# A change to a kernel

A Trainium2 kernel in Tile. Each change is traced through the code before it is run; then its result is given, and at the end why.

## The inputs

From the reference program:

~~~python
D_MODEL = 1024
BATCH = 1
SEQ = 1024
DEPTH = 2
CONV_WIDTH_MIX = D_MODEL // 2
CONV_GROUPS = 8
CONV_K = 3
DIFF_HEADS = 4
DIFF_HEAD_DIM = 64
DIFF_WIDTH = DIFF_HEADS * 2 * DIFF_HEAD_DIM
IN_WIDTH = 3 * CONV_WIDTH_MIX + 3 * DIFF_WIDTH
SPLITS = [CONV_WIDTH_MIX, 2 * CONV_WIDTH_MIX, 3 * CONV_WIDTH_MIX,
          3 * CONV_WIDTH_MIX + DIFF_WIDTH, 3 * CONV_WIDTH_MIX + 2 * DIFF_WIDTH]
Q_BLOCK = 128
ROPE_THETA = 10000.0
SUBLN_EPS = 1e-5
RWKV_HEAD = 64
RWKV_HEADS = D_MODEL // RWKV_HEAD
LORA_DECAY = 64
LORA_AAA = 64
LORA_MV = 32
LORA_GATE = 160
GN_EPS = 64e-5
D_FF = 2816
FFN_CONV_K = 3
DN_ALPHA = (2 * DEPTH) ** 0.25
DN_BETA = (8 * DEPTH) ** -0.25
LN_EPS = 1e-5
N_EVEN = (DEPTH + 1) // 2
N_ODD = DEPTH // 2
kernel_name = 'hybrid_shortconv_diffattn_rwkv7_deepnorm'
~~~

The reference program's inputs, by name, type and shape:

~~~text
x: float32 [1, 1024, 1024]
ev_w_in: float32 [1, 1024, 3072]
ev_conv_w: float32 [1, 3, 512]
ev_lam_q1: float32 [1, 64]
ev_lam_k1: float32 [1, 64]
ev_lam_q2: float32 [1, 64]
ev_lam_k2: float32 [1, 64]
ev_subln_g: float32 [1, 128]
ev_w_out: float32 [1, 1024, 1024]
rw_mix: float32 [1, 6, 1024]
rw_w_r: float32 [1, 1024, 1024]
rw_w_k: float32 [1, 1024, 1024]
rw_w_v: float32 [1, 1024, 1024]
rw_w_o: float32 [1, 1024, 1024]
rw_w0: float32 [1, 1024]
rw_w1: float32 [1, 1024, 64]
rw_w2: float32 [1, 64, 1024]
rw_a0: float32 [1, 1024]
rw_a1: float32 [1, 1024, 64]
rw_a2: float32 [1, 64, 1024]
rw_g1: float32 [1, 1024, 160]
rw_g2: float32 [1, 160, 1024]
rw_k_k: float32 [1, 1024]
rw_k_a: float32 [1, 1024]
rw_r_k: float32 [1, 16, 64]
rw_gn_g: float32 [1, 1024]
rw_gn_b: float32 [1, 1024]
rw_v0: float32 [0, 1024]
rw_v1: float32 [0, 1024, 32]
rw_v2: float32 [0, 32, 1024]
ffn_w_up: float32 [2, 1024, 5632]
ffn_conv_w: float32 [2, 3, 5632]
ffn_conv_b: float32 [2, 5632]
ffn_w_down: float32 [2, 2816, 1024]
ln1_g: float32 [2, 1024]
ln1_b: float32 [2, 1024]
ln2_g: float32 [2, 1024]
ln2_b: float32 [2, 1024]
~~~

## The kernel

This version passes the check below. Parts that the changes do not touch are left out, as marked.

~~~python
import itertools
import math
from contextlib import ExitStack
import numpy as np
import concourse.bass as bass
import concourse.tile as tile
from concourse import mybir
from concourse._compat import with_exitstack
F32 = mybir.dt.float32
F32R = mybir.dt.float32r
AF = mybir.ActivationFunctionType
ALU = mybir.AluOpType
AX = mybir.AxisListType
P = 128
T = 1024
D = 1024
KT = D // P
FF = 2816
NC = FF // P
ALPHA = 4.0 ** 0.25
LN_EPS = 1e-5
GN_EPS = 64e-5
SUB_EPS = 1e-5
LAM_INIT = 0.8 - 0.6 * math.exp(-0.0)
DECAY_C = math.exp(-0.5)
NEG = -1.0e30
AHEAD = 1500
_cols = {}
_n = 0
for _name, _w in (
    ("conv", 12), ("subg", 1),
    ("f0w", 132), ("f0b", 44), ("f1w", 132), ("f1b", 44),
    ("mix", 48), ("w0", 8), ("a0", 8), ("kk", 8), ("ka", 8), ("rk", 8), ("gng", 8), ("gnb", 8),
# ... lines 34 to 37 left out
NPAR = _n
class Kern:
    def __init__(self, ctx, tc, ins, out):
        self.ctx, self.tc, self.nc = ctx, tc, tc.nc
        self.ins, self.out = ins, out
        nc = self.nc
        self.uid = 0
        self.pu = ctx.enter_context(tc.tile_pool(name="pu", bufs=40))
        self.pw = ctx.enter_context(tc.tile_pool(name="pw", bufs=6))
        self.pr = ctx.enter_context(tc.tile_pool(name="pr", bufs=2))
        self.ph = ctx.enter_context(tc.tile_pool(name="ph", bufs=2))
        self.ps = ctx.enter_context(tc.tile_pool(name="ps", bufs=4))
        self.pc = ctx.enter_context(tc.tile_pool(name="pc", bufs=1))
        self.pA = ctx.enter_context(tc.tile_pool(name="pA", bufs=2, space=bass.MemoryType.PSUM))
        self.pB = ctx.enter_context(tc.tile_pool(name="pB", bufs=4, space=bass.MemoryType.PSUM))
        self.pd = ctx.enter_context(tc.tile_pool(name="pd", bufs=1, space=bass.MemoryType.DRAM))
        self.par = self.pc.tile([P, NPAR], F32, name="par")
        nc.sync.dma_start(self.par, ins["par"])
        self.ident = self.pc.tile([P, P], F32, name="ident")
        nc.sync.dma_start(self.ident, ins["ident"])
        self.mhalf = self.pc.tile([P, 16], F32, name="mhalf")
        nc.vector.memset(self.mhalf, -0.5)
    def nm(self, s):
        self.uid += 1
        return f"{s}_{self.uid}"
    def U(self, s="u", dt=F32, shape=(P, 1024)):
        return self.pu.tile(list(shape), dt, tag="u", name=self.nm(s))
    def W(self, s="w", dt=F32R):
        return self.pw.tile([P, 1024], dt, tag="w", name=self.nm(s))
    def RAW(self, s="raw"):
        return self.pr.tile([P, 1024], F32, tag="raw", name=self.nm(s))
    def H(self, s="h"):
        return self.ph.tile([P, 512], F32, tag="h", name=self.nm(s))
    def S(self, w, s="s", tag=None, bufs=None):
        kw = {"bufs": bufs} if bufs else {}
        return self.ps.tile([P, w], F32, tag=tag or f"s{w}", name=self.nm(s), **kw)
    def A(self, s="psA"):
        return self.pA.tile([P, 1024], F32, tag="A", name=self.nm(s))
    def B(self, s="psB"):
        return self.pB.tile([P, 512], F32, tag="B", name=self.nm(s))
    def pc_(self, name, i=0):
        o, w = _cols[name]
        return self.par[:, o + i:o + i + 1]
    def split(self, raw, hi, lo):
        self.nc.scalar.copy(hi, raw)
        self.nc.vector.tensor_sub(lo, raw, hi.bitcast(F32))
    def load_split(self, src, alloc, s="w"):
        raw = self.RAW()
        self.nc.sync.dma_start(raw, src)
        hi, lo = alloc(s + "h", F32R), alloc(s + "l", F32R)
        self.split(raw, hi, lo)
        return hi, lo
    def load_split2(self, src, alloc, s="w", eng=None):
        raw = self.U(s + "r")
        self.nc.sync.dma_start(raw, src)
        hi, lo = alloc(s + "h", F32R), alloc(s + "l", F32R)
        if eng is None:
            self.nc.scalar.copy(hi, raw)
        else:
            eng.tensor_copy(hi, raw)
        self.nc.vector.tensor_sub(lo, raw, hi.bitcast(F32))
        return hi, lo
    def mm3(self, ps, ah, al, bh, bl, first, last):
        nc = self.nc
        nc.tensor.matmul(ps, ah, bh, start=first, stop=False)
        nc.tensor.matmul(ps, ah, bl, start=False, stop=False)
        nc.tensor.matmul(ps, al, bh, start=False, stop=last)
    def split_half(self, src, s="x"):
        t = self.U(s, F32R)
        self.nc.scalar.copy(t[:, :512], src)
        self.nc.vector.tensor_sub(t[:, 512:], src, t[:, :512].bitcast(F32))
        return t
    def col_tile(self, ps, wh, wl, xs, h):
        for kt in range(KT):
            ks = slice(kt * P, kt * P + P)
            x = xs[h][kt]
            self.mm3(ps, wh[:, ks], wl[:, ks], x[:, :512], x[:, 512:], kt == 0, kt == KT - 1)
    def ln_stats(self, r):
        nc = self.nc
        st = self.S(12, "bst")
        for j in range(2):
            nc.vector.bn_stats(st[:, j * 6:j * 6 + 6], r[:, j * 512:j * 512 + 512])
        mv = self.S(2, "mv")
        nc.vector.bn_aggr(mv, st)
        rs = self.S(1, "rstd")
        nc.gpsimd.tensor_scalar(rs, mv[:, 1:2], 1.0, LN_EPS, ALU.mult, ALU.add)
        nc.gpsimd.tensor_tensor(rs, rs, self.mhalf[:, 0:1], op=ALU.pow)
        return mv, rs
    def ln_norm(self, r):
        mv, rs = self.ln_stats(r)
        self.nc.vector.tensor_scalar(r, r, mv[:, 0:1], rs, ALU.subtract, ALU.mult)
        return r
    def bc_row(self, src_row, scale=None):
        t = self.U("bc")
        self.nc.sync.dma_start(t, src_row.broadcast_to([P, D]))
        if scale is not None:
            self.nc.gpsimd.tensor_scalar(t, t, scale, 0.0, ALU.mult, ALU.add)
        return t
    def ln_affine(self, dst, z, gbc, bbc, eng):
        eng.tensor_tensor(dst, z, gbc, op=ALU.mult)
        eng.tensor_tensor(dst, dst, bbc, op=ALU.add)
    def to_channels(self, zs, half, gname, bname, xs=None, xf=None):
        nc = self.nc
        hs = slice(half * 512, half * 512 + 512)
        for kt in range(KT):
            ps = self.B("tp")
            for j in range(4):
                nc.tensor.transpose(ps[:, j * P:j * P + P], zs[j][:, kt * P:kt * P + P], self.ident)
            dst = xf[kt][:, hs] if xf is not None else self.H("xfull")
            nc.scalar.activation(dst, ps, AF.Identity, bias=self.pc_(bname, kt), scale=self.pc_(gname, kt))
            if xs is not None:
                x = self.U("x", F32R)
                nc.vector.tensor_copy(x[:, :512], dst)
                nc.vector.tensor_sub(x[:, 512:], dst, x[:, :512].bitcast(F32))
                xs[half].append(x)
    def ffn(self, l, xs, acc, tail):
        nc = self.nc
        wup, wdn = self.ins["wup"], self.ins["wdn"]
        groups = [list(range(2 * i, 2 * i + 2)) for i in range(9)] + [[18, 19, 20, 21]]
        bname, wname = f"f{l}b", f"f{l}w"
        for gi, grp in enumerate(groups):
# ... lines 159 to 181 left out
            for t in range(8):
# ... lines 183 to 189 left out
                if last:
                    tail(t, acc[t])
    def make_tail(self, gi, bi, row, mode):
        nc = self.nc
        res = {"acc": [], "z": []}
        def tail(t, r):
            if t == 0:
                res["g"], res["b"] = (self.bc_row(x, None if mode == "out" else ALPHA) for x in row)
            z = self.ln_norm(r)
            if mode == "out":
                o = self.U("o")
                self.ln_affine(o, z, res["g"], res["b"], nc.vector if t >= 5 else nc.gpsimd)
                nc.sync.dma_start(self.out[t * P:t * P + P, :], o)
                return
            if t == 0:
                if mode == "hl":
                    res["xs"] = [[], []]
                else:
                    res["xf"] = [self.U("xf") for _ in range(KT)]
            res["z"].append(z)
            an = self.U("acc")
            self.ln_affine(an, z, res["g"], res["b"], nc.gpsimd)
            if mode == "f32":
                nc.sync.dma_start(res["spill"][t], an)
            else:
                res["acc"].append(an)
            if t % 4 == 3:
                zs = res["z"][t - 3:t + 1]
                self.to_channels(zs, t // 4, gi, bi, res.get("xs"), res.get("xf"))
        return tail, res
    def out_proj(self, w, yhl, resid, tail, in_w=(0, 1, 2), eng=None):
        nc = self.nc
        ws = []
        for kt in range(KT):
            ws.append(self.load_split2(w[kt], self.W if kt in in_w else self.U, "wo", eng))
            yield
        for t in range(8):
            for dh in range(2):
                ds_ = slice(dh * 512, dh * 512 + 512)
                ps = self.B("op")
                for kt in range(KT):
                    yh, yl = yhl(kt, t)
                    if dh == 0 and kt == 4:
                        r = self.U("res")
                        nc.sync.dma_start(r, resid[t])
                    self.mm3(ps, yh, yl, ws[kt][0][:, ds_], ws[kt][1][:, ds_], kt == 0, kt == KT - 1)
                    if kt % 4 == 3:
                        if kt == KT - 1:
                            tail(t, r, dh, ps)
                        yield
    def mixer0(self):
        nc, ins = self.nc, self.ins
        xs = [[], []]
        for kt in range(KT):
            raw = self.RAW()
            nc.sync.dma_start(raw, ins["xT"][kt])
            for h in range(2):
                xs[h].append(self.split_half(raw[:, h * 512:h * 512 + 512]))
        cosT = self.U("cos")
        sinT = self.U("sin")
        mneg = self.pc.tile([P, P], F32, tag="sq", name="mneg")
        ones = self.pc.tile([P, 1], F32, name="ones")
# ... lines 252 to 255 left out
        subg = self.pc.tile([P, 1], F32, name="subg")
        nc.gpsimd.tensor_scalar(subg, self.pc_("subg"), 1.0 - LAM_INIT, 0.0, ALU.mult, ALU.add)
        lamt = self.H("lam")
        lamv = lamt[:, 0:256].rearrange("p (a b) -> p a b", b=64)
        nc.sync.dma_start(lamv, ins["lam"].broadcast_to([P, 4, 64]))
        lam = self.pc.tile([P, 4], F32, name="lam")
        lp = lamt[:, 256:384].rearrange("p (a b) -> p a b", b=64)
        nc.vector.tensor_mul(lp[:, 0, :], lamv[:, 0, :], lamv[:, 1, :])
        nc.vector.tensor_mul(lp[:, 1, :], lamv[:, 2, :], lamv[:, 3, :])
        nc.vector.tensor_reduce(lam[:, 0:2], lp, axis=AX.X, op=ALU.add)
        nc.scalar.activation(lam[:, 0:2], lam[:, 0:2], AF.Exp)
        nc.vector.tensor_sub(lam[:, 2:3], lam[:, 0:1], lam[:, 1:2])
        nc.vector.tensor_scalar(lam[:, 3:4], lam[:, 2:3], 1.0, LAM_INIT, ALU.mult, ALU.add)
        win = ins["win"]
        qk = {}
        vt = {}
        ya, yb = [None] * 4, [None] * 4
        def proj_half(w, h):
            ps = self.B("pj")
            self.col_tile(ps, w[0], w[1], xs, h)
            return ps
        def qk_unit(hd, which):
            w = self.load_split(win[12 + which * 4 + hd], self.W, "wq")
            f, rot = self.U("qf"), self.U("qr")
            for h in range(2):
                ps = proj_half(w, h)
                nc.scalar.activation(f[:, h * 512:h * 512 + 512], ps, AF.Copy, scale=0.125 if which == 0 else 1.0)
                yield
            for b in range(2):
                nc.sync.dma_start(rot[b * 64:b * 64 + 32, :], f[b * 64 + 32:b * 64 + 64, :])
                nc.sync.dma_start(rot[b * 64 + 32:b * 64 + 64, :], f[b * 64:b * 64 + 32, :])
            nc.vector.tensor_mul(f, f, cosT)
            nc.vector.tensor_mul(rot, rot, sinT)
            nc.vector.tensor_add(f, f, rot)
            hi, lo = self.U("qh", F32R), self.U("ql", F32R)
            self.split(f, hi, lo)
            qk[hd, which] = (hi, lo)
            yield
        def v_unit(hd):
            w = self.load_split(win[20 + hd], self.W, "wv")
            f = self.U("vf")
            for h in range(2):
                ps = proj_half(w, h)
                nc.scalar.copy(f[:, h * 512:h * 512 + 512], ps)
                yield
            hi, lo = self.U("vh", F32R), self.U("vl", F32R)
            for h in range(2):
                ps = self.B("vt")
                for j in range(4):
                    t = h * 4 + j
                    nc.tensor.transpose(ps[:, j * P:j * P + P], f[:, t * P:t * P + P], self.ident)
                hs = slice(h * 512, h * 512 + 512)
                nc.scalar.copy(hi[:, hs], ps)
                nc.vector.tensor_sub(lo[:, hs], ps, hi[:, hs].bitcast(F32))
            vt[hd] = (hi, lo)
            yield
        def conv_unit(ct):
            w = self.load_split(win[4 + ct], self.W, "wc")
            c = self.U("cc")
            for h in range(2):
                ps = proj_half(w, h)
                nc.scalar.copy(c[:, h * 512:h * 512 + 512], ps)
                yield
            w = self.load_split(win[8 + ct], self.W, "wc")
            u = self.U("cu")
            for h in range(2):
                ps = proj_half(w, h)
                hs = slice(h * 512, h * 512 + 512)
                nc.vector.tensor_mul(u[:, hs], ps, c[:, hs])
                yield
            nc.scalar.activation(c, u, AF.Identity, scale=self.pc_("conv", 8 + ct))
            nc.vector.scalar_tensor_tensor(c[:, 1:], u[:, :T - 1], self.pc_("conv", 4 + ct), c[:, 1:], ALU.mult, ALU.add)
            nc.vector.scalar_tensor_tensor(c[:, 2:], u[:, :T - 2], self.pc_("conv", ct), c[:, 2:], ALU.mult, ALU.add)
            w = self.load_split(win[ct], self.W, "wc")
            for h in range(2):
                ps = proj_half(w, h)
                hs = slice(h * 512, h * 512 + 512)
                nc.vector.tensor_mul(c[:, hs], ps, c[:, hs])
                yield
            ya[ct] = c
        def softmax_tile(hd, i, ats, sub):
            L = (i + 1) * P
            qh, ql = qk[hd, 0]
            kh, kl = qk[hd, 1]
            zz = self.S(2, "zz")
            pm = []
            for m in range(2):
                ms = slice(m * 64, m * 64 + 64)
                qs = slice(i * P, i * P + P)
                ps = self.A("sc")
                for c0 in range(0, L, 512):
                    cs = slice(c0, min(c0 + 512, L))
                    self.mm3(ps[:, cs], qh[ms, qs], ql[ms, qs], kh[ms, cs], kl[ms, cs], True, True)
                nc.vector.tensor_add(ps[:, i * P:L], ps[:, i * P:L], mneg)
                mx = self.S(1, "mx")
                nc.vector.tensor_reduce(mx, ps[:, :L], axis=AX.X, op=ALU.max, negate=True)
                p = self.U("p")
                nc.scalar.activation(p[:, :L], ps[:, :L], AF.Exp, bias=mx, accum_out=zz[:, m:m + 1])
                pm.append(p)
            rz = self.S(2, "rz")
            nc.vector.reciprocal(rz, zz)
            nc.vector.tensor_mul(rz[:, 1:2], rz[:, 1:2], lam[:, 3:4])
            nc.vector.tensor_scalar(pm[1][:, :L], pm[1][:, :L], rz[:, 1:2], None, ALU.mult)
            nc.vector.scalar_tensor_tensor(pm[0][:, :L], pm[0][:, :L], rz[:, 0:1], pm[1][:, :L], ALU.mult, ALU.subtract)
            for g in range((i + 4) // 4):
                n = min(4, i + 1 - g * 4)
                ps = self.B("at")
                for j in range(n):
                    nc.tensor.transpose(ps[:, j * P:j * P + P], pm[0][:, (g * 4 + j) * P:(g * 4 + j + 1) * P], self.ident)
                psv = ps.rearrange("p (j q) -> p j q", q=P)[:, :n, :]
                hv = ats[0][g].rearrange("p (j q) -> p j q", q=256)[:, :n, sub * P:sub * P + P]
                lv = ats[1][g].rearrange("p (j q) -> p j q", q=256)[:, :n, sub * P:sub * P + P]
                nc.scalar.copy(hv, psv)
                nc.vector.tensor_sub(lv, psv, hv.bitcast(F32))
        def attention(hd, pump):
            ot = self.U("ot")
            yb[hd] = ot
            for qp in range(4):
                ng = (2 * qp + 1) // 4 + 1
                ats = ([self.U("ath", F32R) for _ in range(ng)], [self.U("atl", F32R) for _ in range(ng)])
                for sub in range(2):
                    softmax_tile(hd, 2 * qp + sub, ats, sub)
                    pump()
                vh, vl = vt[hd]
                ps = self.B("oT")
                nj = 2 * qp + 2
                for j in range(nj):
                    o = 0 if j < nj - 1 else P
                    js = slice(j * P, j * P + P)
                    g, b = j // 4, (j % 4) * 256
                    self.mm3(ps[:, o:256], vh[:, js], vl[:, js], ats[0][g][:, b + o:b + 256], ats[1][g][:, b + o:b + 256], j == 0, j == nj - 1)
                nc.scalar.copy(ot[:, qp * 256:qp * 256 + 256], ps[:, :256])
            sq = self.U("sq")
            nc.scalar.activation(sq, ot, AF.Square)
            ps = self.B("ss")
            for t in range(8):
                nc.tensor.matmul(ps[:, t:t + 1], sq[:, t * P:t * P + P], ones, start=True, stop=True)
            rs = self.S(8, "rs")
            nc.vector.tensor_scalar(rs, ps[:, :8], 1.0 / P, SUB_EPS, ALU.mult, ALU.add)
            nc.gpsimd.tensor_tensor(rs, rs, self.mhalf[:, :8], op=ALU.pow)
            for h in range(2):
                ps = self.B("rb")
                for j in range(4):
                    t = h * 4 + j
                    nc.tensor.transpose(ps[:, j * P:j * P + P], rs[:, t:t + 1].broadcast_to([P, P]), self.ident)
                hs = slice(h * 512, h * 512 + 512)
                nc.vector.scalar_tensor_tensor(ot[:, hs], ot[:, hs], subg, ps, ALU.mult, ALU.mult)
        def seq(*gens):
            for g in gens:
                yield from g
        def run_all(g):
            for _ in g:
                pass
        run_all(seq(qk_unit(0, 0), qk_unit(0, 1), v_unit(0)))
        for hd in range(4):
            if hd < 3:
                fill = seq(qk_unit(hd + 1, 0), qk_unit(hd + 1, 1), v_unit(hd + 1), conv_unit(hd))
            else:
                fill = seq(conv_unit(3))
            attention(hd, lambda: (next(fill, None), next(fill, None)))
            run_all(fill)
        return self.token_operand(ya + yb)
    def token_operand(self, fs):
        ys = [[self.split_half(f[:, h * 512:h * 512 + 512], "y") for f in fs] for h in range(2)]
        def get(kt, t):
            y, o = ys[t // 4][kt], (t % 4) * P
            return y[:, o:o + P], y[:, 512 + o:512 + o + P]
        return get
    def rwkv(self, xf, then):
        nc, ins = self.nc, self.ins
        pc, pd = self.pc, self.pd
        par = self.par
        mixo = _cols["mix"][0]
        der = pc.tile([P, 80], F32, name="der")
# ... lines 430 to 436 left out
        ind = pc.tile([P, 2], F32, name="ind")
        nc.sync.dma_start(ind, ins["ind"])
        blk = pc.tile([P, P], F32, tag="sq", name="blk")
        nc.sync.dma_start(blk, ins["blk"])
        msk = pc.tile([P, P], F32, name="msk")
        nc.sync.dma_start(msk, ins["msk"])
        gc = pc.tile([P, 2, 2, 2, 16], F32, name="gc")
        gateS = [pd.tile([4, P, T], F32, name=f"gateS{i}") for i in range(2)]
        rTS = [pd.tile([P, T], F32, name=f"rTS{i}") for i in range(8)]
        boS = [pd.tile([P, T], F32, name=f"boS{i}") for i in range(8)]
        xfS = [pd.tile([P, T], F32, name=f"xfS{i}") for i in range(8)]
        for kt in range(KT):
            nc.sync.dma_start(xfS[kt], xf[kt])
        bvS = [pd.tile([4, P, T], F32, name=f"bvS{i}") for i in range(2)]
        vS = [pd.tile([8, P, 512], F32, name=f"vS{i}") for i in range(2)]
        aS, rS = ([pd.tile([4, P, T], F32, name=f"{n}S{i}") for i in range(2)] for n in "ar")
        bkS = [pd.tile([4, P, 2 * T], F32, name=f"bkS{i}") for i in range(2)]
        def variant(i, kt, x=None, h=None, eng=None):
            xm = self.U("xm")
            x = xf[kt] if x is None else x
            o, n = (0, T) if h is None else (h * 512, 512)
            nc.scalar.activation(xm[:, :n], x[:, o:o + n], AF.Identity, scale=onem(i * 8 + kt))
            f = 0 if o else 1
            (eng or nc.vector).scalar_tensor_tensor(xm[:, f:n], x[:, o + f - 1:o + n - 1], self.pc_("mix", i * 8 + kt), xm[:, f:n], ALU.mult, ALU.add)
            return xm
        def ahead(items, make, n=2):
            made = []
            for j in range(len(items) + n):
                if j < len(items):
                    made.append(make(items[j]))
                if j >= n:
                    yield items[j - n], made[j - n]
        def split2(src):
            t = self.U("xv", F32R)
            nc.vector.tensor_copy(t[:, :512], src)
            nc.vector.tensor_sub(t[:, 512:], src, t[:, :512].bitcast(F32))
            return t
        def spread(i, src=None):
            xs = [[], []]
            def make(kt):
                x = None
                if src is not None:
                    x = self.U("xf")
                    nc.sync.dma_start(x, src[kt])
                return variant(i, kt, x)
# ... lines 482 to 503 left out
        gfS = [pd.tile([P, T], F32, name=f"gfS{i}") for i in range(2)]
# ... lines 505 to 522 left out
        def project(xs, w, evac, by_half=False):
# ... lines 524 to 542 left out
            for ct in range(2, 8):
# ... lines 544 to 552 left out
                yield
        def drain(gen, n=1000):
            for _ in range(n):
                try:
                    next(gen)
                except StopIteration as e:
                    return e.value
        def r_evac(ct, ps):
            f = self.U("rT")
            nc.scalar.copy(f, ps)
            nc.sync.dma_start(rTS[ct], f)
        xs = [[], []]
# ... lines 565 to 567 left out
        lo = loras()
        kops = spread(2)
        for j, _ in enumerate(project(xs, ins["wr"], r_evac, True)):
# ... lines 571 to 602 left out
        def lora2_w(j, lo_first):
            raw = self.RAW()
            nc.sync.dma_start(raw, ins["lo2"][j])
            st, tmp = self.U("l2s", F32R), self.U("l2t", F32R)
            hi, lo = (slice(64, 128), slice(0, 64)) if lo_first else (slice(0, 64), slice(64, 128))
            nc.scalar.copy(tmp, raw)
            nc.scalar.copy(st[hi, :], raw[hi, :])
            nc.vector.tensor_sub(st[lo, :], raw[lo, :], tmp[lo, :].bitcast(F32))
            return st
# ... lines 612 to 617 left out
        half = lambda h: slice(h * 64, h * 64 + 64)
        def lora2(st, rows, hi, cs):
            pss = []
            for h in range(2):
                hs = slice(h * 512, h * 512 + 512)
                ps = self.B("l2")
                nc.tensor.matmul(ps, st[:, cs], hi[:, hs], start=True, stop=False)
                nc.tensor.matmul(ps, st[rows, cs], hid[rows, hs], start=False, stop=True)
                pss.append(ps)
            return pss
# ... lines 628 to 685 left out
        def k_step(ct, psk):
            if ct == 7:
                xv.append(drain(spread(3, xfS)))
            if parts:
                drain(parts[-1])
            parts.append(k_evac(ct, psk))
            drain(parts[-1], 1)
        for j, _ in enumerate(project(kops, ins["wk"], k_step)):
# ... lines 694 to 697 left out
        def load_bv(ct):
            bvs[ct] = self.U("bv")
            nc.sync.dma_start(bvs[ct], boS[ct])
# ... lines 701 to 722 left out
        ST = pc.tile([P, 2, 256], F32, name="ST")
        nc.gpsimd.memset(ST, 0.0)
        YS = [[pd.tile([P, 1024], F32, name=f"YS{q}_{i}") for i in range(2)] for q in range(4)]
        mbc = [msk[:, j * 64:j * 64 + 64].rearrange("p (o b t) -> p o b t", o=1, b=1).broadcast_to([P, 2, 4, 64]) for j in range(2)]
        Z = [self.W("z", F32) for _ in range(2)]
        for z in Z:
            nc.gpsimd.memset(z, 0.0)
        turn = [0]
        def chunk_operands(q, g, s, a):
            bk, z = self.W("bk", F32), Z[turn[0]]
            turn[0] = 1 - turn[0]
            nc.sync.dma_start(bk.rearrange("p (i c) -> p i c", i=2), bkS[g][2 * s:2 * s + 2, :, q * 512:q * 512 + 512].rearrange("i p c -> p i c"))
            zv = z.rearrange("p (i h c) -> p i h c", i=2, h=2)
            for hd in range(2):
                nc.sync.dma_start(zv[half(hd), :, hd, :], (aS, rS)[a][g][2 * s:2 * s + 2, half(hd), q * 256:q * 256 + 256].rearrange("i p c -> p i c"))
            return bk, z.rearrange("p (i h c t) -> p i h c t", i=2, h=2, t=64)
        def chunk_products(bk, zv, i):
            ps = self.B("am")
            for c in range(4):
                nc.tensor.matmul(ps[:, c * P:c * P + P].rearrange("p (h t) -> p h t", h=2), bk[:, i * 512 + c * P:i * 512 + c * P + P], zv[:, i, :, c, :], start=True, stop=True)
            return ps.rearrange("p (c h t) -> p h c t", c=4, h=2)
        def prepare1(q, g, u):
            XS = []
            tD = pd.tile([2, 32, 32, 32], F32, name=self.nm("tD"))
# ... lines 747 to 759 left out
            G = self.U("G")
# ... lines 761 to 764 left out
            R = self.W("R", F32)
# ... lines 766 to 780 left out
            tT = pd.tile([2, 32, 16, 2, 32], F32, name=self.nm("tT"))
            tU = pd.tile([32, 32, 32], F32, name=self.nm("tU"))
# ... lines 783 to 787 left out
        def prepare3(q, g, u):
            AR, BKT = [], []
# ... lines 790 to 805 left out
        def prepare2(q, g, u):
            XS, tT, tU = u["XS"], u["tT"], u["tU"]
            TT = self.U("TT")
# ... lines 809 to 836 left out
            XV = []
            RB = self.U("rb")
# ... lines 839 to 850 left out
        def chunks(work, pump):
# ... lines 852 to 880 left out
            with hot():
                for q, g, u, c, ps, po in at:
# ... lines 883 to 890 left out
                    if c < 3:
                        for s in range(2):
                            F = half(s)
# ... lines 894 to 903 left out
        def finish(q, g, O):
# ... lines 905 to 911 left out
            Y = self.W("Y", F32)
# ... lines 913 to 939 left out
        U_ = [{} for _ in range(n_u)]
        none = iter(())
        p1, p2, p3 = ((lambda i, f=f: f(*units[i], U_[i]) if i < n_u else none) for f in (prepare1, prepare2, prepare3))
        def chain(*gens):
            for gen in gens:
                yield from gen
        pre = chain(p1(0), p1(1), p3(0), p2(0), p1(2))
        vgen = project(xv[0], ins["wv"], v_evac)
        gen = gates()
        for ct in range(8):
# ... lines 950 to 957 left out
        hl = {}
        def take(q, g):
            if (q, g) not in hl:
                hl[q, g] = self.load_split2(YS[q][g], self.U, "yh")
            return hl[q, g]
        def get(kt, t):
            h, l = take(t // 2, kt // 4)
            o = (kt % 4) * 256 + (t % 2) * P
            return h[:, o:o + P], l[:, o:o + P]
        after = then(get)
        tail = none
# ... lines 969 to 972 left out
        for i in range(n_u + 1):
            g1, g2, g3, tl = p1(i + 3), p2(i + 1), p3(i + 1), tail
            count = [0]
            def pump():
                p = count[0]
                count[0] += 1
                if p in (0, 2, 3, 4):
                    drain(g2, 1)
                if p in (5, 6, 7, 8):
                    drain(g3, 1)
                drain(g1, 1)
                drain(gen, 1)
                if p in (0, 2, 4, 5, 7):
                    drain(tl, 1)
                if (i, p) in early:
                    take(early[i, p], 0)
                    take(early[i, p], 1)
                drain(after, steps.get((i, p), 0))
# ... lines 991 to 997 left out
        for _ in range(5):
# ... lines 999 to 1002 left out
def build(tc, ins, out, stop=None):
    with ExitStack() as ctx:
        k = Kern(ctx, tc, ins, out)
        nc = k.nc
        def res_tail(alpha, tail):
            def f(t, r, dh, ps):
                ds_ = slice(dh * 512, dh * 512 + 512)
                nc.vector.scalar_tensor_tensor(r[:, ds_], r[:, ds_], alpha, ps, ALU.mult, ALU.add)
                if dh == 1:
                    tail(t, r)
            return f
        y0 = k.mixer0()
        tail, r0 = k.make_tail("l0g", "l0b", (ins["lng"][0:1, :], ins["lnb"][0:1, :]), "hl")
        x = ins["x"]
        for _ in k.out_proj(ins["wout"], y0, [x[t * P:t * P + P, :] for t in range(8)], res_tail(ALPHA, tail)):
            pass
# ... lines 1019 to 1026 left out
        tail, r1 = k.make_tail("l1g", "l1b", (ins["lng"][1:2, :], ins["lnb"][1:2, :]), "f32")
        r1["spill"] = [k.pd.tile([P, D], F32, name=f"resS{t}") for t in range(8)]
        k.ffn(0, r0["xs"], r0["acc"], tail)
        r2 = {}
        def mix_out(get):
            tail, res = k.make_tail("l2g", "l2b", (ins["lng"][2:3, :], ins["lnb"][2:3, :]), "hl")
            yield from k.out_proj(ins["wo"], get, r1["spill"], res_tail(1.0, tail), in_w=(3, 4), eng=nc.vector)
            r2.update(res)
# ... lines 1035 to 1039 left out
        tail, _ = k.make_tail(None, None, (ins["lng"][3:4, :], ins["lnb"][3:4, :]), "out")
# ... lines 1041 to 1047 left out
    def cols(w):
        n = w.shape[1] // P
        return np.ascontiguousarray(w.reshape(KT, P, n, P).transpose(2, 1, 0, 3)).reshape(n, P, KT * P)
# ... lines 1051 to 1057 left out
    def lo1(w, reps):
        w = np.concatenate([w] * reps, axis=1)
        w = np.concatenate([w, w[:, :P - w.shape[1]]], axis=1) if w.shape[1] < P else w
        return np.ascontiguousarray(w.reshape(KT, P, P).transpose(1, 0, 2)).reshape(P, KT * P)
# ... lines 1062 to 1065 left out
    par = np.zeros((P, NPAR), np.float32)
    def put(name, a):
        a = np.asarray(a).reshape(-1, P).T
        c, w = _cols[name]
        assert a.shape[1] == w, (name, a.shape)
        par[:, c:c + w] = a
# ... lines 1072 to 1080 left out
    lng = np.stack([f["ln1_g"][0], f["ln2_g"][0], f["ln1_g"][1], f["ln2_g"][1]])
    lnb = np.stack([f["ln1_b"][0], f["ln2_b"][0], f["ln1_b"][1], f["ln2_b"][1]])
# ... lines 1083 to 1089 left out
    pw = (10000.0 ** (np.arange(0, 64, 2) / 64.0)).astype(np.float32)
# ... lines 1091 to 1103 left out
def kernel(**inputs):
    import concourse.bacc as bacc
    from concourse.bass_utils import run_bass_kernel_spmd
    arrays = pack(inputs)
    nc = bacc.Bacc("TRN2", target_bir_lowering=False, num_devices=1)
    ins = {n: nc.dram_tensor(n, a.shape, mybir.dt.from_np(a.dtype), kind="ExternalInput").ap() for n, a in arrays.items()}
    out = nc.dram_tensor("out", (T, D), F32, kind="ExternalOutput").ap()
    with tile.TileContext(nc, schedule_with_timeline_sim=True) as tc:
        build(tc, ins, out)
    r = run_bass_kernel_spmd(nc, [arrays], core_ids=[0])
    return r.results[0]["out"].reshape(1, T, D)
~~~

## The check

Each version is built for the chip and then run in the instruction-level simulator with its race detector on. The run must end, and the outputs must be finite and agree with the reference within bounds. A version can fail by a data race, a semaphore race, a deadlock, NaN or inf, wrong values, a read of memory that it has not written, or a refusal by the build. The simulator fills memory that was never written with NaN and refuses most reads of bytes that still belong to an earlier tile. Tile gives a tile its slot at its first write; tiles of one tag take their slots in the order in which the code first writes them, while other ready work may be reordered; a deadlock over slots is found when the kernel is built.

## Change 1, to the kernel above

~~~diff
--- before.py
+++ after.py
@@ -25,6 +25,8 @@
 DECAY_C = math.exp(-0.5)
 NEG = -1.0e30
 AHEAD = 1500
+FILL0 = (1, 1, 1, 1, 2, 2, 2, 2)
+FILL3 = (2, 2, 2, 0, 0, 0, 0, 0)
 _cols = {}
 _n = 0
 for _name, _w in (
@@ -237,8 +239,11 @@
                         if kt == KT - 1:
                             tail(t, r, dh, ps)
                         yield
-    def mixer0(self):
+    def mixer0(self, then):
         nc, ins = self.nc, self.ins
+        win = ins["win"]
+        load_w = lambda ct: self.load_split(win[ct], self.W, "wi")
+        first = [load_w(12 + 4 * which) for which in range(2)]
         xs = [[], []]
         for kt in range(KT):
             raw = self.RAW()
@@ -255,32 +260,28 @@
         nc.vector.memset(ones, 1.0)
         subg = self.pc.tile([P, 1], F32, name="subg")
         nc.gpsimd.tensor_scalar(subg, self.pc_("subg"), 1.0 - LAM_INIT, 0.0, ALU.mult, ALU.add)
-        lamt = self.H("lam")
-        lamv = lamt[:, 0:256].rearrange("p (a b) -> p a b", b=64)
-        nc.sync.dma_start(lamv, ins["lam"].broadcast_to([P, 4, 64]))
         lam = self.pc.tile([P, 4], F32, name="lam")
-        lp = lamt[:, 256:384].rearrange("p (a b) -> p a b", b=64)
-        nc.vector.tensor_mul(lp[:, 0, :], lamv[:, 0, :], lamv[:, 1, :])
-        nc.vector.tensor_mul(lp[:, 1, :], lamv[:, 2, :], lamv[:, 3, :])
-        nc.vector.tensor_reduce(lam[:, 0:2], lp, axis=AX.X, op=ALU.add)
-        nc.scalar.activation(lam[:, 0:2], lam[:, 0:2], AF.Exp)
-        nc.vector.tensor_sub(lam[:, 2:3], lam[:, 0:1], lam[:, 1:2])
-        nc.vector.tensor_scalar(lam[:, 3:4], lam[:, 2:3], 1.0, LAM_INIT, ALU.mult, ALU.add)
-        win = ins["win"]
-        qk = {}
-        vt = {}
+        def make_lam():
+            lamt = self.H("lam")
+            lamv = lamt[:, 0:256].rearrange("p (a b) -> p a b", b=64)
+            nc.sync.dma_start(lamv, ins["lam"].broadcast_to([P, 4, 64]))
+            lp = lamt[:, 256:384].rearrange("p (a b) -> p a b", b=64)
+            nc.vector.tensor_mul(lp[:, 0, :], lamv[:, 0, :], lamv[:, 1, :])
+            nc.vector.tensor_mul(lp[:, 1, :], lamv[:, 2, :], lamv[:, 3, :])
+            nc.vector.tensor_reduce(lam[:, 0:2], lp, axis=AX.X, op=ALU.add)
+            nc.scalar.activation(lam[:, 0:2], lam[:, 0:2], AF.Exp)
+            nc.vector.tensor_sub(lam[:, 2:3], lam[:, 0:1], lam[:, 1:2])
+            nc.vector.tensor_scalar(lam[:, 3:4], lam[:, 2:3], 1.0, LAM_INIT, ALU.mult, ALU.add)
+        qk, vt = {}, {}
         ya, yb = [None] * 4, [None] * 4
         def proj_half(w, h):
             ps = self.B("pj")
             self.col_tile(ps, w[0], w[1], xs, h)
             return ps
-        def qk_unit(hd, which):
-            w = self.load_split(win[12 + which * 4 + hd], self.W, "wq")
-            f, rot = self.U("qf"), self.U("qr")
-            for h in range(2):
-                ps = proj_half(w, h)
-                nc.scalar.activation(f[:, h * 512:h * 512 + 512], ps, AF.Copy, scale=0.125 if which == 0 else 1.0)
-                yield
+        def evac_qk(f, ps, h, which):
+            nc.scalar.activation(f[:, h * 512:h * 512 + 512], ps, AF.Copy, scale=0.125 if which == 0 else 1.0)
+        def rope(hd, which, f):
+            rot = self.U("qr")
             for b in range(2):
                 nc.sync.dma_start(rot[b * 64:b * 64 + 32, :], f[b * 64 + 32:b * 64 + 64, :])
                 nc.sync.dma_start(rot[b * 64 + 32:b * 64 + 64, :], f[b * 64:b * 64 + 32, :])
@@ -290,55 +291,58 @@
             hi, lo = self.U("qh", F32R), self.U("ql", F32R)
             self.split(f, hi, lo)
             qk[hd, which] = (hi, lo)
-            yield
+        def qk_unit(hd, which):
+            w = load_w(12 + which * 4 + hd)
+            f = self.U("qf")
+            for h in range(2):
+                evac_qk(f, proj_half(w, h), h, which)
+                if h == 1:
+                    rope(hd, which, f)
+                yield
         def v_unit(hd):
-            w = self.load_split(win[20 + hd], self.W, "wv")
+            w = load_w(20 + hd)
             f = self.U("vf")
-            for h in range(2):
-                ps = proj_half(w, h)
-                nc.scalar.copy(f[:, h * 512:h * 512 + 512], ps)
-                yield
-            hi, lo = self.U("vh", F32R), self.U("vl", F32R)
-            for h in range(2):
+            vt[hd] = (self.U("vh", F32R), self.U("vl", F32R))
+            for h in range(2):
+                hs = slice(h * 512, h * 512 + 512)
+                nc.scalar.copy(f[:, hs], proj_half(w, h))
                 ps = self.B("vt")
                 for j in range(4):
                     t = h * 4 + j
                     nc.tensor.transpose(ps[:, j * P:j * P + P], f[:, t * P:t * P + P], self.ident)
-                hs = slice(h * 512, h * 512 + 512)
+                hi, lo = vt[hd]
                 nc.scalar.copy(hi[:, hs], ps)
                 nc.vector.tensor_sub(lo[:, hs], ps, hi[:, hs].bitcast(F32))
-            vt[hd] = (hi, lo)
-            yield
+                yield
         def conv_unit(ct):
-            w = self.load_split(win[4 + ct], self.W, "wc")
+            w = load_w(4 + ct)
             c = self.U("cc")
             for h in range(2):
-                ps = proj_half(w, h)
-                nc.scalar.copy(c[:, h * 512:h * 512 + 512], ps)
+                nc.scalar.copy(c[:, h * 512:h * 512 + 512], proj_half(w, h))
                 yield
-            w = self.load_split(win[8 + ct], self.W, "wc")
+            w = load_w(8 + ct)
             u = self.U("cu")
             for h in range(2):
-                ps = proj_half(w, h)
                 hs = slice(h * 512, h * 512 + 512)
-                nc.vector.tensor_mul(u[:, hs], ps, c[:, hs])
+                nc.vector.tensor_mul(u[:, hs], proj_half(w, h), c[:, hs])
+                if h == 1:
+                    nc.scalar.activation(c, u, AF.Identity, scale=self.pc_("conv", 8 + ct))
+                    nc.vector.scalar_tensor_tensor(c[:, 1:], u[:, :T - 1], self.pc_("conv", 4 + ct), c[:, 1:], ALU.mult, ALU.add)
+                    nc.vector.scalar_tensor_tensor(c[:, 2:], u[:, :T - 2], self.pc_("conv", ct), c[:, 2:], ALU.mult, ALU.add)
                 yield
-            nc.scalar.activation(c, u, AF.Identity, scale=self.pc_("conv", 8 + ct))
-            nc.vector.scalar_tensor_tensor(c[:, 1:], u[:, :T - 1], self.pc_("conv", 4 + ct), c[:, 1:], ALU.mult, ALU.add)
-            nc.vector.scalar_tensor_tensor(c[:, 2:], u[:, :T - 2], self.pc_("conv", ct), c[:, 2:], ALU.mult, ALU.add)
-            w = self.load_split(win[ct], self.W, "wc")
-            for h in range(2):
-                ps = proj_half(w, h)
+            w = load_w(ct)
+            ya[ct] = c
+            for h in range(2):
                 hs = slice(h * 512, h * 512 + 512)
-                nc.vector.tensor_mul(c[:, hs], ps, c[:, hs])
+                nc.vector.tensor_mul(c[:, hs], proj_half(w, h), c[:, hs])
                 yield
-            ya[ct] = c
-        def softmax_tile(hd, i, ats, sub):
+        def scores(hd, i):
             L = (i + 1) * P
             qh, ql = qk[hd, 0]
             kh, kl = qk[hd, 1]
             zz = self.S(2, "zz")
-            pm = []
+            p = self.U("p")
+            pm = [p, p[:, 512:]] if L <= 512 else [p, self.U("p")]
             for m in range(2):
                 ms = slice(m * 64, m * 64 + 64)
                 qs = slice(i * P, i * P + P)
@@ -349,78 +353,144 @@
                 nc.vector.tensor_add(ps[:, i * P:L], ps[:, i * P:L], mneg)
                 mx = self.S(1, "mx")
                 nc.vector.tensor_reduce(mx, ps[:, :L], axis=AX.X, op=ALU.max, negate=True)
-                p = self.U("p")
-                nc.scalar.activation(p[:, :L], ps[:, :L], AF.Exp, bias=mx, accum_out=zz[:, m:m + 1])
-                pm.append(p)
+                nc.scalar.activation(pm[m][:, :L], ps[:, :L], AF.Exp, bias=mx, accum_out=zz[:, m:m + 1])
             rz = self.S(2, "rz")
             nc.vector.reciprocal(rz, zz)
             nc.vector.tensor_mul(rz[:, 1:2], rz[:, 1:2], lam[:, 3:4])
             nc.vector.tensor_scalar(pm[1][:, :L], pm[1][:, :L], rz[:, 1:2], None, ALU.mult)
-            nc.vector.scalar_tensor_tensor(pm[0][:, :L], pm[0][:, :L], rz[:, 0:1], pm[1][:, :L], ALU.mult, ALU.subtract)
+            nc.vector.scalar_tensor_tensor(p[:, :L], p[:, :L], rz[:, 0:1], pm[1][:, :L], ALU.mult, ALU.subtract)
+            return p
+        ats = {}
+        def turn(hd, i, p):
+            qp, sub = i // 2, i % 2
+            ng = (2 * qp + 1) // 4 + 1
+            if sub == 0:
+                ats[hd, qp] = ([self.U("ath", F32R) for _ in range(ng)], [self.U("atl", F32R) for _ in range(ng)])
+            at = ats[hd, qp]
             for g in range((i + 4) // 4):
                 n = min(4, i + 1 - g * 4)
                 ps = self.B("at")
                 for j in range(n):
-                    nc.tensor.transpose(ps[:, j * P:j * P + P], pm[0][:, (g * 4 + j) * P:(g * 4 + j + 1) * P], self.ident)
+                    nc.tensor.transpose(ps[:, j * P:j * P + P], p[:, (g * 4 + j) * P:(g * 4 + j + 1) * P], self.ident)
                 psv = ps.rearrange("p (j q) -> p j q", q=P)[:, :n, :]
-                hv = ats[0][g].rearrange("p (j q) -> p j q", q=256)[:, :n, sub * P:sub * P + P]
-                lv = ats[1][g].rearrange("p (j q) -> p j q", q=256)[:, :n, sub * P:sub * P + P]
+                hv = at[0][g].rearrange("p (j q) -> p j q", q=256)[:, :n, sub * P:sub * P + P]
+                lv = at[1][g].rearrange("p (j q) -> p j q", q=256)[:, :n, sub * P:sub * P + P]
                 nc.scalar.copy(hv, psv)
                 nc.vector.tensor_sub(lv, psv, hv.bitcast(F32))
-        def attention(hd, pump):
-            ot = self.U("ot")
-            yb[hd] = ot
-            for qp in range(4):
-                ng = (2 * qp + 1) // 4 + 1
-                ats = ([self.U("ath", F32R) for _ in range(ng)], [self.U("atl", F32R) for _ in range(ng)])
-                for sub in range(2):
-                    softmax_tile(hd, 2 * qp + sub, ats, sub)
-                    pump()
-                vh, vl = vt[hd]
-                ps = self.B("oT")
-                nj = 2 * qp + 2
-                for j in range(nj):
-                    o = 0 if j < nj - 1 else P
-                    js = slice(j * P, j * P + P)
-                    g, b = j // 4, (j % 4) * 256
-                    self.mm3(ps[:, o:256], vh[:, js], vl[:, js], ats[0][g][:, b + o:b + 256], ats[1][g][:, b + o:b + 256], j == 0, j == nj - 1)
-                nc.scalar.copy(ot[:, qp * 256:qp * 256 + 256], ps[:, :256])
+        def values(hd, qp):
+            at = ats[hd, qp]
+            vh, vl = vt[hd]
+            ps = self.B("oT")
+            nj = 2 * qp + 2
+            for j in range(nj):
+                o = 0 if j < nj - 1 else P
+                js = slice(j * P, j * P + P)
+                g, b = j // 4, (j % 4) * 256
+                self.mm3(ps[:, o:256], vh[:, js], vl[:, js], at[0][g][:, b + o:b + 256], at[1][g][:, b + o:b + 256], j == 0, j == nj - 1)
+            if qp == 0:
+                yb[hd] = self.U("ot")
+            nc.scalar.copy(yb[hd][:, qp * 256:qp * 256 + 256], ps[:, :256])
+        def norm_stats(hd, ts):
             sq = self.U("sq")
-            nc.scalar.activation(sq, ot, AF.Square)
+            v = slice(ts[0] * P, ts[-1] * P + P)
+            nc.scalar.activation(sq[:, v], yb[hd][:, v], AF.Square)
             ps = self.B("ss")
-            for t in range(8):
+            for t in ts:
                 nc.tensor.matmul(ps[:, t:t + 1], sq[:, t * P:t * P + P], ones, start=True, stop=True)
             rs = self.S(8, "rs")
-            nc.vector.tensor_scalar(rs, ps[:, :8], 1.0 / P, SUB_EPS, ALU.mult, ALU.add)
-            nc.gpsimd.tensor_tensor(rs, rs, self.mhalf[:, :8], op=ALU.pow)
-            for h in range(2):
+            v = slice(ts[0], ts[-1] + 1)
+            nc.vector.tensor_scalar(rs[:, v], ps[:, v], 1.0 / P, SUB_EPS, ALU.mult, ALU.add)
+            nc.gpsimd.tensor_tensor(rs[:, v], rs[:, v], self.mhalf[:, v], op=ALU.pow)
+            return rs
+        def norm_apply(hd, ts, rs):
+            n = len(ts)
+            for h in range(0, n, 4):
+                m = min(4, n - h)
                 ps = self.B("rb")
-                for j in range(4):
-                    t = h * 4 + j
+                for j in range(m):
+                    t = ts[h + j]
                     nc.tensor.transpose(ps[:, j * P:j * P + P], rs[:, t:t + 1].broadcast_to([P, P]), self.ident)
-                hs = slice(h * 512, h * 512 + 512)
-                nc.vector.scalar_tensor_tensor(ot[:, hs], ot[:, hs], subg, ps, ALU.mult, ALU.mult)
+                v = yb[hd][:, ts[h] * P:(ts[h] + m) * P]
+                nc.vector.scalar_tensor_tensor(v, v, subg, ps[:, :m * P], ALU.mult, ALU.mult)
+        ys = [{}, {}]
+        y3 = []
+        def operands(h):
+            for kt, f in enumerate(ya + yb[:3]):
+                ys[h][kt] = self.split_half(f[:, h * 512:h * 512 + 512], "y")
+        def operand3(ts):
+            if not y3:
+                y3.extend(self.U("y3", F32R) for _ in range(2))
+            v = slice(ts[0] * P, ts[-1] * P + P)
+            self.split(yb[3][:, v], y3[0][:, v], y3[1][:, v])
+        def get(kt, t):
+            if kt == KT - 1:
+                return tuple(y[:, t * P:t * P + P] for y in y3)
+            y, o = ys[t // 4][kt], (t % 4) * P
+            return y[:, o:o + P], y[:, 512 + o:512 + o + P]
+        def drain(gen, n=1000):
+            for _ in range(n):
+                if next(gen, self) is self:
+                    return
         def seq(*gens):
             for g in gens:
                 yield from g
-        def run_all(g):
-            for _ in g:
-                pass
-        run_all(seq(qk_unit(0, 0), qk_unit(0, 1), v_unit(0)))
+        fs = [self.U("qf") for _ in range(2)]
+        pss = [[self.B("pj") for _ in range(2)] for _ in range(2)]
+        for kt in range(KT):
+            ks = slice(kt * P, kt * P + P)
+            for h in range(2):
+                x = xs[h][kt]
+                for which in range(2):
+                    wh, wl = first[which]
+                    self.mm3(pss[which][h], wh[:, ks], wl[:, ks], x[:, :512], x[:, 512:], kt == 0, kt == KT - 1)
+        for which in range(2):
+            for h in range(2):
+                evac_qk(fs[which], pss[which][h], h, which)
+            rope(0, which, fs[which])
+        make_lam()
+        drain(v_unit(0))
+        after = then(get)
+        fills = [seq(conv_unit(hd), qk_unit(hd + 1, 0), qk_unit(hd + 1, 1), v_unit(hd + 1)) for hd in range(3)]
+        fills.append(conv_unit(3))
+        late = []
+        prev = None
+        def follow(hd, i, p):
+            turn(hd, i, p)
+            if i % 2 == 0:
+                return
+            qp = i // 2
+            values(hd, qp)
+            ts = [2 * qp, 2 * qp + 1] if hd == 3 else list(range(8)) if qp == 3 else None
+            if ts:
+                rs = norm_stats(hd, ts)
+                def apply():
+                    norm_apply(hd, ts, rs)
+                    if hd == 3:
+                        operand3(ts)
+                late.append(apply)
+        plan = [FILL0] * 3 + [FILL3]
         for hd in range(4):
-            if hd < 3:
-                fill = seq(qk_unit(hd + 1, 0), qk_unit(hd + 1, 1), v_unit(hd + 1), conv_unit(hd))
-            else:
-                fill = seq(conv_unit(3))
-            attention(hd, lambda: (next(fill, None), next(fill, None)))
-            run_all(fill)
-        return self.token_operand(ya + yb)
-    def token_operand(self, fs):
-        ys = [[self.split_half(f[:, h * 512:h * 512 + 512], "y") for f in fs] for h in range(2)]
-        def get(kt, t):
-            y, o = ys[t // 4][kt], (t % 4) * P
-            return y[:, o:o + P], y[:, 512 + o:512 + o + P]
-        return get
+            for i in range(8):
+                p = scores(hd, i)
+                drain(fills[hd], plan[hd][i])
+                for f in late:
+                    f()
+                del late[:]
+                if prev:
+                    follow(*prev)
+                prev = (hd, i, p)
+                if hd == 3 and i == 3:
+                    drain(after, KT)
+                    operands(0)
+                if hd == 3 and i > 3:
+                    drain(after, 4)
+            drain(fills[hd])
+        follow(*prev)
+        operands(1)
+        drain(after, 4)
+        for f in late:
+            f()
+        drain(after)
     def rwkv(self, xf, then):
         nc, ins = self.nc, self.ins
         pc, pd = self.pc, self.pd
@@ -1011,11 +1081,13 @@
                 if dh == 1:
                     tail(t, r)
             return f
-        y0 = k.mixer0()
-        tail, r0 = k.make_tail("l0g", "l0b", (ins["lng"][0:1, :], ins["lnb"][0:1, :]), "hl")
+        r0 = {}
         x = ins["x"]
-        for _ in k.out_proj(ins["wout"], y0, [x[t * P:t * P + P, :] for t in range(8)], res_tail(ALPHA, tail)):
-            pass
+        def first_out(get):
+            tail, res = k.make_tail("l0g", "l0b", (ins["lng"][0:1, :], ins["lnb"][0:1, :]), "hl")
+            yield from k.out_proj(ins["wout"], get, [x[t * P:t * P + P, :] for t in range(8)], res_tail(ALPHA, tail))
+            r0.update(res)
+        k.mixer0(first_out)
         if stop == "m0":
             for t in range(8):
                 nc.sync.dma_start(out[t * P:t * P + P, :], r0["acc"][t])
~~~

### Trace

1. Hunks in order.
- Constants `FILL0`, `FILL3`: numbers of yields taken per score tile.
- `mixer0(self, then)`: `first` loads two weights early, tags "raw" and "w" (6 slots).
- The lambda work moves into `make_lam`, tag "h".
- `qk_unit` splits into `evac_qk` and `rope`; `v_unit` and `conv_unit` now yield after finishing their work.
- `softmax_tile` becomes `scores` (p tiles, tag "u") and `turn` (`ats`, tag "u"), one tile apart.
- `attention` becomes `values`, `norm_stats`, `norm_apply`; `operands`, `operand3` and `get` replace `token_operand`.
- First q/k projection: four "B" PSUM tiles open together.
- New main loop: `out_proj` runs as generator `after` inside head 3.
- `build`: `first_out` wraps `make_tail` and `out_proj`.

2. Do the four open accumulation groups collide? `pss = [[self.B("pj") ...` takes four tiles, and pB has `bufs=4` with one [P, 512] fp32 tile per 2 KiB bank. The Trainium skill's PSUM page says `first_mm` clears bits over its own bank and written quadrants only, so four banks keep four groups apart. `evac_qk` then empties each before `v_unit(0)` needs another. Closed.

3. Does the "w" tag hold? `first` takes 4 of 6; `v_unit(0)` takes 2. Later each unit's pair is dead after its two halves. `conv_unit(3)` has 6 yields, and `FILL3 = (2, 2, 2, 0, ...)` consumes them by i=2. `out_proj` takes all 6 at i=3 for kt 0, 1, 2. Nothing later in mixer0 asks for "w". Closed.

4. Are fills complete before use? conv 6 + qk 2 + qk 2 + v 2 = 12, and FILL0 sums to 12. `rope` runs before the h=1 yield, so `qk[hd+1]` exists before `scores(hd+1, 0)`. `vt[hd]` is written in full before `values(hd, 0)`, emitted two tiles into that head. Closed by `drain(fills[hd])`.

5. Is each half of p written before it is read? For L <= 512, `p[:, 512:]` receives map 1 in columns 512 to 512+L, and map 0 lies in 0 to L; no overlap. For L = 640 a second tile is used. Transposes read `p[:, :L]` only. `norm_stats` writes `sq[:, v]` and `rs[:, v]` and reads just those columns. With two-token groups `norm_apply` uses m=2, columns `ts[0]*P` to `(ts[0]+2)*P`. Closed.

6. Is `get(7, t)` ready in time? At hd=3, i=2, `follow(3,1)` queues ts=[0,1]; at i=3 `f()` runs `operand3`, so y3 covers t=0,1. Then `drain(after, KT)` yields eight weight loads, and `operands(0)` makes seven y tiles. At i=4, `drain(after, 4)` is exactly t=0 (two yields per dh). Tokens 2,3 are applied at i=5, and t=2 runs at i=6. Tokens 4,5 are applied at i=7; t=4 runs after the loop, and [6,7] is applied before t=6. Closed for data.

7. The "u" tag has 40 slots. Is it enough in head 2? At i=6: xs 16, cos/sin 2, qk2 4, vt2 2, ya 3, yb 3, q of head 3 2, p(2,5) 1, ats(2,2) 4 = 37. Scores add 2 and drop 1: 38. `qf`, `qr` make 40; `qh` can take `qr`'s slot, and `ql` would be the 41st. It need not wait for ever: `turn(2,5)` and `values(2,2)` write only tiles that already hold slots (both groups of `ats` were first written by `turn(2,4)`, yb[2] at qp 0), so five slots come free without `ql`. This one stalls but clears.

8. Head 3, after i=3. xs, cos and sin are dead. Live: qk3 4, vt3 2, ya 4, yb 4, y3 2, output weights 10 (`in_w=(0, 1, 2)` leaves kt 3 to 7 in U, hi and lo), ys[0] 7. That is 33; p(3,3) and two ats(3,1) tiles make 36. Fits.

9. i=4. `scores(3,4)` has L=640, so two p tiles: 38, then 37 when the second dies. `follow(3,3)` frees p(3,3) and ats(3,1): 34. `drain(after, 4)` runs t=0: `r = self.U("res")` 35; `bc_row` twice 37; `an = self.U("acc")` 38. None of these four dies: r becomes z, kept by `res["z"].append(z)` for `to_channels` at t=3; the bc rows serve tails 1 to 7; acc goes to `res["acc"]` for the ffn.

10. i=5. `scores(3,5)`, L=768, takes p tiles 39 and 40; the second dies: 39. The late `operand3([2,3])` needs no new tile. Then `follow(3,4)` calls `turn`, sub=0, qp=2, ng = 5//4+1 = 2: four new `ats` tiles. First writes in order: hv g0 takes slot 40; lv g0 is the 41st tile.

11. Can any of the 40 come free without lv g0, as happened in step 7?
- p(3,4) waits for the g=1 transposes, whose copy first-writes ath[1], later in the tag's order.
- p(3,5) waits for `turn(3,5)`, which writes the same ats tiles. ath[0] and vt wait for `values(3,2)`, which needs all four.
- qk3 waits for scores(3,6) and (3,7), whose p tiles come later in the tag.
- ya and yb[0..2] wait for `operands(1)`, later y tiles. yb[3] waits for values(3,2), and y3 for that and for all output tiles.
- ys[0] and the 10 weights wait for t=1 onward: each finishes into a `res` tile, later in the tag, and only 4 "B" banks exist to hold unfinished sums.
- r0, acc0 and the two bc rows wait for tails at t>=1 or the ffn.
So every holder depends on a tile queued behind the blocked one. The order of first writes within a tag is fixed, so reordering other ready work does not help.

12. Could the tally be too high by three? At i=5 the parts are 4+2+4+4+2+10+7+1+2+1 = 37 plus two p tiles = 39; four ats tiles make 43. The diff leaves `bufs=40` alone. The passing kernel had no attention tiles live beside output weights, since `out_proj` started after `mixer0` returned, so its success does not contradict this count.

13. Remaining places: `make_lam` runs before the first `scores`; `get` returns F32R pairs as before; `r0.update(res)` runs when `drain(after)` exhausts the generator. Several bodies (ffn, parts of build) are left out and do not bear on this.

14. Weighing: data order, PSUM groups and operand forms hold. The "u" slots in head 3 run out by three at `turn(3,4)`, on every schedule that keeps the tag's order. The forecast is a slot deadlock, found when the kernel is built.

Verdict before the run: it deadlocks (chance of passing: 6 in 100).

### Result

The version deadlocked.

~~~text
DeadlockException: Deadlock detected!
Tile blk_8600 (needed by I-8601, InstDMACopy from kernel.py::510) is waiting for a slot of tag 'sq' of pool 'pc' (bufs=1); all of that tag's slots are held by mneg_165.
Tile raw_749_4208 (needed by I-4209, InstDMACopy from kernel.py::88) is waiting for a slot of tag 'raw' of pool 'pr' (bufs=2); all of that tag's slots are held by raw_741_4142, raw_744_4148.
Tile wuh_745_4150 (needed by I-4152, InstTensorCopy from kernel.py::84) is waiting for a slot of tag 'w' of pool 'pw' (bufs=6); all of that tag's slots are held by woh_534_3065, woh_537_3071, woh_540_3077, wol_535_3066, wol_538_3072, wol_541_3078.
Tile sc_632_3519 (needed by I-3520, InstMatmult from kernel.py::104) is waiting for a slot of tag 'A' of pool 'pA' (bufs=2); all of that tag's slots are held by sc_611_3383, sc_613_3394.
Tile oT_618_3422 (needed by I-3423, InstMatmult from kernel.py::104) is waiting for a slot of tag 'B' of pool 'pB' (bufs=4); all of that tag's slots are held by at_600_3310, at_617_3417, op_601_3314, op_603_3342.
Tile atl_598_3302 (needed by I-3313, InstTensorTensor from kernel.py::379) is waiting for a slot of tag 'u' of pool 'pu' (bufs=40); all of that tag's slots are held by acc_585_3260, ath_595_3299, ath_596_3300, atl_597_3301, bc_580_3245, bc_581_3248, cc_197_1137, cc_336_1924, cc_475_2711, cc_66_416, ot_232_1353, ot_371_2140, ot_516_3014, ot_93_566, qh_413_2408, qh_436_2524, ql_414_2409, ql_437_2525, res_578_3204, vh_453_2597, vl_454_2598, woh_543_3083, woh_546_3089, woh_549_3095, woh_552_3101, woh_555_3107, wol_544_3084, wol_547_3090, wol_550_3096, wol_553_3102, wol_556_3108, y3_528_3051, y3_52 [cut]
If the tiles on a line above must be live at the same time, raise bufs= for their tag or give some of them another tag.
  line 1183, in kernel: with tile.TileContext(nc, schedule_with_timeline_sim=True) as tc:
~~~

## Trying a fix

Steps 9 to 11 found this. `atl_598`, from `turn(3, 4)`, waits on tag `u`; its printed holders include `res_578`, `bc_580`, `bc_581`, `acc_585`; the list is cut. Holding token 0 back until head 3's last `ats` have slots avoids more SBUF.

~~~diff
--- before.py
+++ after.py
@@ -483,6 +483,6 @@
                     drain(after, KT)
                     operands(0)
-                if hd == 3 and i > 3:
-                    drain(after, 4)
+                if hd == 3 and i == 7:
+                    drain(after, 8)
             drain(fills[hd])
         follow(*prev)
~~~

The 33 standing tiles, four `ats`, one older `p` and two new `p` make 40 at i=6. At i=7 `qk` dies after the scores, so tokens 0 and 1 raise 34 to 40, and `turn(3, 7)` and `values(3, 3)` need no new slot before they free seven. The tightest later point is `res` of token 7: 39 live tiles plus it make 40. Risks are that exact fit and a numeric fault hidden so far; the counts make passing likely. Chance of passing: 86 in 100.

The patched version passed the check.

The pass confirms that the later tokens fit the 40 slots; it does not test the forecast's slot counts, and the patched version was not run on a chip. The patch cures the fault. It gives up part of the overlap: weights and `operands(0)` still start at i=3, but tokens 0 and 1 move to i=7, and tokens 2 and 3 follow the loop.

## Why change 1 failed

The deciding rule is the check's text: tiles of one tag are first written in the order in which the code writes them. The number of slots is the code's `bufs=40`.

The message bears out the tag and the head, with a shortage of one tile. At `turn(3, 4)` there are 33 standing tiles, four for token 0 (res, two bc rows, acc) and four `ats`: 41. Both p tiles of scores 4 and 5 can end at their transposes into PSUM, so they do not count. The fourth `ats` tile is the one that waits. `values(3, 2)` needs it, while the bc rows and res wait for later tails and acc waits for the ffn.

The lines on "A" and "B" follow from it, and those on "raw", "w" and "sq" name later stages. Before the change `out_proj` began after `mixer0` returned, so no `ats` tile lived beside its weights.

On a chip. The build stops while the instructions are being ordered, so no program exists and nothing reaches a chip.

The trace in hindsight. Step 8's and step 9's live set, with `bufs=40`, decided it, and the predicted deadlock is right; the exact blocked tile is not.
Step 10, "lv g0 is the 41st tile": the message shows `atl_597` holding a slot; `atl_598`, lv of g=1, is the one that waits.
Step 11, "p(3,4) waits for the g=1 transposes, whose copy first-writes ath[1]" and "p(3,5) waits for `turn(3,5)`, which writes the same ats tiles": a p tile ends at its transposes, which write PSUM; `at_600` and `at_617` held slots, so both p tiles could go. "every holder depends on" fails for these two.
Step 14, "run out by three": 43 less the two p tiles is 41, short by one.
The patched version's pass shows that head 2, which the patch leaves alone, does not deadlock; it does not show whether step 7's stall occurs.

To carry over. When a projection with resident weights is moved inside an attention loop, add up the live tiles of the shared tag at each loop turn, and end each tile at its last reader, a transpose into PSUM included, before naming the blocked one. A tally above `bufs=` is a deadlock if, at a blocked tile, every holder depends on that tile or on a tile of the tag queued behind it; if some holder can end without them, it can be a stall that clears.
